# A change to a kernel

A Trainium2 kernel in Tile. Each change is traced through the code before it is run; then its result is given, and at the end why.

## The reference

~~~python
import jax, jax.numpy as jnp
from jax import lax
import numpy as np
D_MODEL = 1024
BATCH = 1
SEQ = 512
DEPTH = 1
N_META = 16
HGRN_DK = 128
HGRN_HEADS = D_MODEL // HGRN_DK
HGRN_DV = D_MODEL // HGRN_HEADS
HGRN_WIDTH = HGRN_HEADS * HGRN_DK
CHUNK = 64
POOL_WINDOWS = (2, 4, 8, 16)
POOL_GROUPS = len(POOL_WINDOWS)
POOL_GROUP_DIM = 128
POOL_WIDTH = POOL_GROUPS * POOL_GROUP_DIM
D_FF = -(-8 * D_MODEL // (3 * 256)) * 256
EPS = 1e-6
SPLIT_SIZES = (HGRN_WIDTH, HGRN_WIDTH, HGRN_HEADS * HGRN_DV, HGRN_HEADS * HGRN_DV,
               POOL_WIDTH, D_MODEL, D_MODEL)
SPLIT_POINTS = tuple(int(v) for v in np.cumsum(SPLIT_SIZES)[:-1])
IN_WIDTH = int(sum(SPLIT_SIZES))
kernel_name = "hgrn2_pool_gated_hybrid"
def rmsnorm(x, g):
    xf = x.astype(jnp.float32)
    y = xf * lax.rsqrt(jnp.mean(xf * xf, axis=-1, keepdims=True) + EPS)
    return (y * g.astype(jnp.float32)).astype(x.dtype)
def hgrn2_chunked(q, k, v, log_f):
    B, L, H, DK = q.shape
    DV = v.shape[-1]
    nc = L // CHUNK
    def to_chunks(t):
        return t.reshape(B, nc, CHUNK, H, t.shape[-1]).transpose(1, 0, 3, 2, 4)
    qc, kc, vc, gc = to_chunks(q), to_chunks(k), to_chunks(v), to_chunks(log_f)
    causal = jnp.tril(jnp.ones((CHUNK, CHUNK), dtype=bool))[None, None, :, :, None]
    def step(S, inp):
        qi, ki, vi, gi = inp
        b = jnp.cumsum(gi, axis=2)
        b_last = b[:, :, -1:, :]
        o_inter = jnp.einsum('bhtd,bhde->bhte', qi * jnp.exp(b), S)
        diff = b[:, :, :, None, :] - b[:, :, None, :, :]
        decay = jnp.exp(jnp.where(causal, diff, -jnp.inf))
        scores = jnp.einsum('bhtd,bhsd,bhtsd->bhts', qi, ki, decay)
        o_intra = jnp.einsum('bhts,bhse->bhte', scores, vi)
        S_new = (jnp.exp(b_last)[:, :, 0, :, None] * S
                 + jnp.einsum('bhsd,bhse->bhde', ki * jnp.exp(b_last - b), vi))
        return S_new, o_inter + o_intra
    S0 = jnp.zeros((B, H, DK, DV), dtype=jnp.float32)
    _, o = lax.scan(step, S0, (qc, kc, vc, gc))
    return o.transpose(1, 0, 3, 2, 4).reshape(B, L, H, DV)
def causal_multiscale_pool(u):
    B, L, _ = u.shape
    uf = u.astype(jnp.float32).reshape(B, L, POOL_GROUPS, POOL_GROUP_DIM)
    cs = jnp.cumsum(uf, axis=1)
    pos = jnp.arange(1, L + 1, dtype=jnp.float32)
    outs = []
    for gi, w in enumerate(POOL_WINDOWS):
        c = cs[:, :, gi]
        shifted = jnp.pad(c, ((0, 0), (w, 0), (0, 0)))[:, :L]
        cnt = jnp.minimum(pos, float(w))[None, :, None]
        outs.append((c - shifted) / cnt - uf[:, :, gi])
    return jnp.stack(outs, axis=2)
def setup_inputs(seed: int = 0) -> dict:
    key = jax.random.key(seed)
    ks = jax.random.split(key, 17)
    f32 = jnp.float32
    def w(k, shape, fan_in):
        return jax.random.normal(k, shape, f32) * (fan_in ** -0.5)
    def gain(k, shape):
        return 1.0 + 0.02 * jax.random.normal(k, shape, f32)
    return {
        "x": jax.random.normal(ks[0], (BATCH, SEQ, D_MODEL), f32),
        "meta_tokens": jax.random.normal(ks[1], (N_META, D_MODEL), f32),
        "norm_mix_g": gain(ks[2], (DEPTH, D_MODEL)),
        "w_in": w(ks[3], (DEPTH, D_MODEL, IN_WIDTH), D_MODEL),
        "lb_raw": 0.5 * jax.random.normal(ks[4], (DEPTH + 1, HGRN_WIDTH), f32),
        "hgrn_norm_g": gain(ks[5], (DEPTH, HGRN_DV)),
        "pool_w": w(ks[6], (DEPTH, POOL_GROUPS, POOL_GROUP_DIM, POOL_GROUP_DIM), POOL_GROUP_DIM),
        "pool_scale": gain(ks[7], (DEPTH, POOL_WIDTH)),
        "w_branch_a": w(ks[8], (DEPTH, HGRN_HEADS * HGRN_DV, D_MODEL), HGRN_HEADS * HGRN_DV),
        "w_branch_b": w(ks[9], (DEPTH, POOL_WIDTH, D_MODEL), POOL_WIDTH),
        "w_out": w(ks[10], (DEPTH, D_MODEL, D_MODEL), D_MODEL),
        "norm_ffn_g": gain(ks[11], (DEPTH, D_MODEL)),
        "w_ffn_gate": w(ks[12], (DEPTH, D_MODEL, D_FF), D_MODEL),
        "w_ffn_up": w(ks[13], (DEPTH, D_MODEL, D_FF), D_MODEL),
        "w_ffn_down": w(ks[14], (DEPTH, D_FF, D_MODEL), D_FF),
        "norm_final_g": gain(ks[15], (D_MODEL,)),
    }
def reference(x, meta_tokens, norm_mix_g, w_in, lb_raw, hgrn_norm_g, pool_w, pool_scale,
              w_branch_a, w_branch_b, w_out, norm_ffn_g, w_ffn_gate, w_ffn_up, w_ffn_down,
              norm_final_g):
    f32 = jnp.float32
    B = x.shape[0]
    meta = jnp.broadcast_to(meta_tokens[None].astype(x.dtype), (B, N_META, D_MODEL))
    h = jnp.concatenate([meta, x], axis=1)
    L = h.shape[1]
    pad = CHUNK - N_META
    lb_all = jnp.cumsum(jax.nn.softmax(lb_raw.astype(f32), axis=0), axis=0)
    def front_pad_heads(t):
        return jnp.pad(t, ((0, 0), (pad, 0), (0, 0))).reshape(B, pad + L, HGRN_HEADS, -1)
    for l in range(DEPTH):
        n = rmsnorm(h, norm_mix_g[l])
        proj = n @ w_in[l]
        zq, zf, zi, zog, zpool, zga, zgb = jnp.split(proj, SPLIT_POINTS, axis=-1)
        lb = lb_all[l]
        q = jax.nn.silu(zq.astype(f32))
        f = lb + (1.0 - lb) * jax.nn.sigmoid(zf.astype(f32))
        k = 1.0 - f
        log_f = jnp.log(f)
        v = zi.astype(f32)
        o = hgrn2_chunked(front_pad_heads(q), front_pad_heads(k),
                          front_pad_heads(v), front_pad_heads(log_f))[:, pad:]
        o = rmsnorm(o, hgrn_norm_g[l]).reshape(B, L, HGRN_HEADS * HGRN_DV)
        y_a = (o * jax.nn.silu(zog.astype(f32))).astype(h.dtype)
        pooled = causal_multiscale_pool(zpool)
        y_b = jnp.einsum('blgc,gcd->blgd', pooled, pool_w[l].astype(f32)).reshape(B, L, POOL_WIDTH)
        y_b = (y_b * pool_scale[l].astype(f32)).astype(h.dtype)
        merged = (jax.nn.sigmoid(zga) * (y_a @ w_branch_a[l])
                  + jax.nn.sigmoid(zgb) * (y_b @ w_branch_b[l]))
        h = h + merged @ w_out[l]
        n2 = rmsnorm(h, norm_ffn_g[l])
        h = h + (jax.nn.silu(n2 @ w_ffn_gate[l]) * (n2 @ w_ffn_up[l])) @ w_ffn_down[l]
    return rmsnorm(h, norm_final_g)[:, N_META:]
_drawn_inputs = setup_inputs
def setup_inputs(seed=0):
    import zlib
    import numpy as np
    out = dict(_drawn_inputs(seed))
    spreads = {}
    factors = {'meta_tokens': 2.872,
     'norm_mix_g': 4.128,
     'lb_raw': 3.059,
     'hgrn_norm_g': 23.577,
     'pool_scale': 22.086,
     'norm_ffn_g': 15.952,
     'norm_final_g': 8.171}
    for name, (base, spread) in spreads.items():
        noise = np.random.default_rng([zlib.crc32(name.encode()), seed]).standard_normal(out[name].shape)
        drawn = base * np.exp(spread * noise) if base else spread * noise
        out[name] = __import__('jax').numpy.asarray(drawn.astype(out[name].dtype))
    for name, factor in factors.items():
        out[name] = (out[name] * factor).astype(out[name].dtype)
    return out
~~~

## The kernel

This version passes the check below. Parts that the changes do not touch are left out, as marked.

~~~python
from contextlib import ExitStack
import concourse.bass as bass
import concourse.tile as tile
from concourse import mybir
from concourse.masks import make_identity
from concourse._compat import with_exitstack
F32 = mybir.dt.float32
F32R = mybir.dt.float32r
I32 = mybir.dt.int32
AF = mybir.ActivationFunctionType
ALU = mybir.AluOpType
AX = mybir.AxisListType
P = 128
D = 1024
T = 512
NM = 16
TT = T + NM
KT = D // P
NH = 8
NG = 4
NC = T // P
POOL = 512
DFF = 2816
# ... lines 24 to 30 stand in the diff
def hybrid_layer(ctx: ExitStack, tc: tile.TileContext, x, meta_tokens, norm_mix_g, w_in, lb_raw,
                 hgrn_norm_g, pool_w, pool_scale, w_branch_a, w_branch_b, w_out, norm_ffn_g,
                 w_ffn_gate, w_ffn_up, w_ffn_down, norm_final_g, out):
    nc = tc.nc
    cst = ctx.enter_context(tc.tile_pool(name="cst", bufs=1))
    wp = ctx.enter_context(tc.tile_pool(name="wp", bufs=3))
    big = ctx.enter_context(tc.tile_pool(name="big", bufs=1))
    g4 = ctx.enter_context(tc.tile_pool(name="g4", bufs=22))
    sm = ctx.enter_context(tc.tile_pool(name="sm", bufs=2))
    psm = ctx.enter_context(tc.tile_pool(name="psm", bufs=5, space=bass.MemoryType.PSUM))
    psh = ctx.enter_context(tc.tile_pool(name="psh", bufs=3, space=bass.MemoryType.PSUM))
    w_in = w_in[0]
    w_branch_a, w_branch_b, w_out = w_branch_a[0], w_branch_b[0], w_out[0]
    w_ffn_gate, w_ffn_up, w_ffn_down = w_ffn_gate[0], w_ffn_up[0], w_ffn_down[0]
    def g4t(name, dt=F32, shape=(P, 1024)):
        return g4.tile(list(shape), dt, tag="g4", name=name)
    def t5(name, cols=T):
        return sm.tile([P, TT], F32, tag="t5", name=name, bufs=8)[:, 0:cols]
    def bank(pool, name):
        return pool.tile([P, 512], F32, tag=pool.name, name=name)
    xt = []
    for c in range(NC):
        t = g4t(f"x{c}")
        xt.append(t)
    xm = g4t("xm")
    gmb = g4t("gmb")
    prow = cst.tile([32, P], F32, name="prow")
    pw = cst.tile([P, 4, P], F32, name="pw")
    def load_x(c):
# ... lines 60 to 78 stand in the diff
            self.src, self.raw, self.parts, self.used = [], [], [], 0
        def add(self, src, kt, cols):
            self.src.append((src, kt, cols))
        def load(self, n):
            while len(self.raw) < min(n, len(self.src)):
                i = len(self.raw)
                src, kt, cols = self.src[i]
                raw = wp.tile([P, kt, cols], F32, tag="wr", name=f"wr{i}")
                nc.sync.dma_start(raw, src.rearrange("(k p) c -> p k c", p=P))
                self.raw.append(raw)
        def split(self, n):
            n = min(n, len(self.src))
            self.load(n)
            while len(self.parts) < n:
                self.high()
                self.low()
        def high(self):
            i = len(self.parts)
            _, kt, cols = self.src[i]
            h = wp.tile([P, kt, cols], F32R, tag="wh", name=f"wh{i}")
            nc.scalar.copy(out=h, in_=self.raw[i])
            self.parts.append([h])
        def low(self):
            i = len(self.parts) - 1
            _, kt, cols = self.src[i]
            l = wp.tile([P, kt, cols], F32R, tag="wl", name=f"wl{i}")
            nc.vector.tensor_sub(l, self.raw[i], f32(self.parts[i][0]))
            self.parts[i].append(l)
        def get(self, ahead=1):
            i = self.used
            self.used += 1
            self.split(i + 1 + ahead)
            self.load(i + 3 + ahead)
            return self.parts[i]
    W = Weights()
    def add_rows(w, rows, c0, cols, kn):
        for r in range(0, rows, kn * P):
            W.add(w[r:r + kn * P, c0:c0 + cols], kn, cols)
    def mm3(ps, sh, sl, mh, ml, first=True, last=True):
        nc.tensor.matmul(ps, sh, mh, start=first, stop=False)
        nc.tensor.matmul(ps, sh, ml, start=False, stop=False)
        nc.tensor.matmul(ps, sl, mh, start=False, stop=last)
    def rstd_of(ss, n, dim, name, rows=P):
        r = sm.tile([P, 4], F32, tag="rstd", name=name, bufs=6)
        nc.gpsimd.tensor_scalar(out=r[:rows, :n], in0=ss[:rows], scalar1=1.0 / dim, scalar2=EPS,
# ... lines 124 to 137 stand in the diff
        add_rows(w_in, D, O_GA + j * 256, 256, 4)
        add_rows(w_branch_a, D, j * 256, 256, 4)
    for half in range(2):
        add_rows(w_out, D, half * 512, 512, 2)
    for j in range(NF // 2):
        add_rows(w_ffn_gate, D, j * 256, 256, 4)
        add_rows(w_ffn_up, D, j * 256, 256, 4)
    for half in range(2):
        add_rows(w_ffn_down, DFF, half * 512, 512, 2)
    nTh = big.tile([P, KT, TT], F32R, tag="bigA", name="nTh")
    nTl = big.tile([P, KT, TT], F32R, tag="bigB", name="nTl")
    def squares(src, rows, name):
        sq = g4t(f"sq_{name}")
        ss = sm.tile([P, 1], F32, tag="ss", name=f"ss_{name}", bufs=4)
        nc.scalar.activation(sq[:rows], src[:rows], AF.Square, accum_out=ss[:rows])
        return rstd_of(ss, 1, D, f"r_{name}", rows)
    def scale_rows(src, r, rows, gb, name):
        n = g4t(f"n_{name}")
        nc.vector.scalar_tensor_tensor(out=n[:rows], in0=src[:rows], scalar=r[:rows, 0:1],
                                       in1=gb[:rows], op0=ALU.mult, op1=ALU.mult)
        return n
    def norm_rows(src, rows, gb, name):
        return scale_rows(src, squares(src, rows, name), rows, gb, name)
    def transposes(n, rows, name, q, pool=psh):
        ps = bank(pool, f"tp_{name}{q}")
        for j in range(4):
            k = 4 * q + j
            nc.tensor.transpose(ps[:, j * P:j * P + rows], n[:rows, k * P:(k + 1) * P],
                                ident[:rows, :rows])
        return ps.rearrange("p (k t) -> p k t", t=P)[:, :, :rows]
    def high_part(v, rows, th, col, q):
        nc.scalar.copy(out=th[:, 4 * q:4 * q + 4, col:col + rows], in_=v)
# ... lines 170 to 187 left out
    nc.sync.dma_start(xm[:NM], meta_tokens)
# ... lines 189 to 191 left out
    par = cst.tile([P, 29], F32, name="par")
    lmx = cst.tile([P, 8], F32, name="lmx")
    le = cst.tile([P, 16], F32, name="le")
    lb = cst.tile([P, 8], F32, name="lb")
    oml = cst.tile([P, 8], F32, name="oml")
    pscale = par[:, 16:20]
    hgain = par[:, 20:21]
    def load_parameters():
        pps = bank(psm, "pps")
        nc.tensor.transpose(pps[:, 0:29], prow[0:29, :], ident[0:29, 0:29])
        nc.vector.tensor_copy(par, pps[:, 0:29])
    def parameters():
# ... lines 204 to 210 left out
        nc.vector.tensor_scalar(out=oml, in0=lb, scalar1=-1.0, scalar2=1.0, op0=ALU.mult, op1=ALU.add)
    NT = lambda k: (nTh[:, k, :], nTl[:, k, :])
    def pair(hs, ls):
        def f(k):
            ts = slice((k % 2) * T, (k % 2 + 1) * T)
            return hs[k // 2][:, ts], ls[k // 2][:, ts]
        return f
    def product(name, mov, nk, done, cuts=((0, T),)):
        pss = [[bank(psm, f"pj_{name}{j}{i}")[:, 0:b - a] for i, (a, b) in enumerate(cuts)] for j in range(2)]
        for k0 in range(0, nk, 4):
            wh, wl = W.get()
            for j in range(2):
                js = slice(j * P, (j + 1) * P)
                for k in range(4):
                    mh, ml = mov(k0 + k)
                    for ps, (a, b) in zip(pss[j], cuts):
                        mm3(ps, wh[:, k, js], wl[:, k, js], mh[:, a:b], ml[:, a:b],
                            k0 + k == 0, k0 + k == nk - 1)
                    yield
                if k0 + 4 == nk:
                    done(j, pss[j])
    CUT = 256
    METAS = ((0, CUT), (CUT, TT))
    oT = [None] * NG
    grp = [None] * NG
    def load_group(g, first=False):
        F, kk, qq = g4t(f"F{g}"), g4t(f"k{g}"), g4t(f"q{g}")
        Fm = sm.tile([P, 2, NM], F32, tag="Fm", name=f"Fm{g}")
        km = sm.tile([P, 2, NM], F32, tag="km", name=f"km{g}")
        vt = big.tile([P, D], F32, tag=f"tok{g}", name=f"v{g}")
        vm = sm.tile([NM, 2 * P], F32, tag="vm", name=f"vm{g}")
        grp[g] = F, kk, qq, Fm, km, vt, vm
        def f_done(hh, ps):
            hd = 2 * g + hh
            p0, p1 = ps
            fv = F[:, hh * T:(hh + 1) * T]
            nc.scalar.activation(fv[:, 0:CUT], p0, AF.Sigmoid)
            nc.scalar.activation(fv[:, CUT:T], p1[:, 0:T - CUT], AF.Sigmoid)
            nc.scalar.activation(Fm[:, hh, :], p1[:, T - CUT:TT - CUT], AF.Sigmoid)
            for t, o in ((fv, kk[:, hh * T:(hh + 1) * T]), (Fm[:, hh, :], km[:, hh, :])):
                nc.vector.tensor_scalar(out=t, in0=t, scalar1=oml[:, hd:hd + 1],
                                        scalar2=lb[:, hd:hd + 1], op0=ALU.mult, op1=ALU.add)
                nc.vector.tensor_scalar(out=o, in0=t, scalar1=-1.0, scalar2=1.0,
                                        op0=ALU.mult, op1=ALU.add)
        if first:
            yield from first_product(f_done)
        else:
            yield from product(f"f{g}", NT, KT, f_done, METAS)
        vT = []
        def v_done(hh, ps):
            t = t5(f"vT{g}{hh}", TT)
            nc.scalar.copy(out=t[:, 0:CUT], in_=ps[0])
            nc.scalar.copy(out=t[:, CUT:TT], in_=ps[1])
            vT.append(t)
        yield from product(f"v{g}", NT, KT, v_done, METAS)
        def q_done(hh, ps):
            sg = t5(f"sgq{g}{hh}")
            nc.scalar.activation(sg, ps[0], AF.Sigmoid)
            nc.vector.tensor_mul(qq[:, hh * T:(hh + 1) * T], ps[0], sg)
        for i, _ in enumerate(product(f"q{g}", NT, KT, q_done)):
            yield
            if i in (4, 5):
                pt = bank(psh, f"pvt{g}{i}")
                for c2 in range(2):
                    for hh in range(2):
                        c = 2 * (i - 4) + c2
                        nc.tensor.transpose(pt[:, c2 * 256 + hh * P:c2 * 256 + (hh + 1) * P],
                                            vT[hh][:, c * P:(c + 1) * P], ident)
                nc.scalar.copy(out=vt[:, (i - 4) * 512:(i - 3) * 512], in_=pt)
            elif i == 6:
                pt = bank(psh, f"pvm{g}")
                for hh in range(2):
                    nc.tensor.transpose(pt[:NM, hh * P:(hh + 1) * P], vT[hh][:, T:TT], ident)
                nc.vector.tensor_copy(vm, pt[:NM, 0:2 * P])
    def first_product(done):
        pss = [[bank(psm, f"pj_f0{j}{i}")[:, 0:b - a] for i, (a, b) in enumerate(METAS)] for j in range(2)]
# ... lines 287 to 289 left out
        warm = bank(psh, "warm")
        for i in range(22):
            nc.tensor.transpose(warm[:, 0:P], ident, ident)
        def hl(v, rows, col, q):
            high_part(v, rows, nTh, col, q)
            low_part(v, rows, nTh, nTl, col, q)
        def part(i, b):
            a, e = METAS[i]
            h, l = W.parts[b]
            for p in range(3):
                for j in range(2):
                    js = slice(j * P, (j + 1) * P)
                    for k in range(4):
                        mh, ml = NT(4 * b + k)
                        nc.tensor.matmul(pss[j][i], (h, l, h)[p][:, k, js], (mh, mh, ml)[p][:, a:e],
                                         start=b == 0 and p == 0 and k == 0, stop=b == 1 and p == 2 and k == 3)
        r0 = squares(xt[0], P, "x0")
        r1 = squares(xt[1], P, "x1")
        n0 = scale_rows(xt[0], r0, P, gmb, "x0")
        n1 = scale_rows(xt[1], r1, P, gmb, "x1")
        hl(transposes(n0, P, "x0", 0), P, 0, 0)
        hl(transposes(n0, P, "x0", 1), P, 0, 1)
        load_parameters()
        W.high()
        W.low()
        hl(transposes(n1, P, "x1", 0), P, P, 0)
        hl(transposes(n1, P, "x1", 1), P, P, 1)
        part(0, 0)
        r2 = squares(xt[2], P, "x2")
        W.high()
        W.low()
        part(0, 1)
        r3 = squares(xt[3], P, "x3")
        rm = squares(xm, NM, "m")
        n2_ = scale_rows(xt[2], r2, P, gmb, "x2")
        n3 = scale_rows(xt[3], r3, P, gmb, "x3")
        nm_ = g4t("n_m")
# ... lines 327 to 334 stand in the diff
            nc.tensor.transpose(tm[:, k, :], nm_[:NM, k * P:(k + 1) * P], ident[:NM, :NM])
# ... lines 336 to 341 stand in the diff
        part(1, 0)
        part(1, 1)
        W.used = 2
        W.load(5)
        for j in range(2):
# ... lines 347 to 427 stand in the diff
            for hh in range(2):
                nc.tensor.transpose(pt[c // 2][:, (c % 2) * 256 + hh * P:(c % 2) * 256 + (hh + 1) * P],
# ... lines 430 to 436 stand in the diff
                nc.tensor.matmul(pU[c // 2][:, (c % 2) * 256 + hh * P:(c % 2) * 256 + (hh + 1) * P],
                                 khT[:, c * 256 + hh * P:c * 256 + (hh + 1) * P],
                                 vt[:, c * 256 + hh * P:c * 256 + (hh + 1) * P], start=True, stop=True)
        for c in range(3):
# ... lines 441 to 453 stand in the diff
            for c2 in range(2):
                c = 2 * cp + c2
# ... lines 456 to 462 stand in the diff
            nc.scalar.activation(sq, po, AF.Square)
            ss = sm.tile([P, 4], F32, tag="oss", name=f"oss{g}_{cp}")
            nc.vector.reduce_sum(ss, sq.rearrange("p (i e) -> p i e", e=P), axis=AX.X)
            r = rstd_of(ss, 4, P, f"or{g}_{cp}")
# ... lines 467 to 473 stand in the diff
            for c in range(4):
                nc.tensor.transpose(pt[:, c * P:(c + 1) * P], on[:, c * 256 + hh * P:c * 256 + (hh + 1) * P], ident)
            nc.scalar.activation(og[:, hh * T:(hh + 1) * T], pt, AF.Copy, scale=hgain)
        oT[g] = og
    ybh, ybl, mB = [None] * 2, [None] * 2, [None] * 4
    pls = [None] * 4
    def pool_sums(i):
        def p_done(j, ps):
            g = 2 * i + j
            win = 2 << g
            p0, p1 = ps
            u = t5(f"u{g}", TT)
            nc.scalar.copy(out=u[:, NM:NM + CUT], in_=p0)
            nc.scalar.copy(out=u[:, NM + CUT:TT], in_=p1[:, 0:T - CUT])
            nc.scalar.copy(out=u[:, 0:NM], in_=p1[:, T - CUT:TT - CUT])
            s, lo = u, 0
            for e in range(g + 1):
                st = 1 << e
                lo2 = lo + st if e < g else NM
                s2 = t5(f"us{g}_{e}", TT)
                nc.vector.tensor_add(s2[:, lo2:TT], s[:, lo2:TT], s[:, lo2 - st:TT - st])
                s, lo = s2, lo2
            pl = t5(f"pl{g}")
            nc.vector.scalar_tensor_tensor(out=pl, in0=s[:, NM:TT], scalar=1.0 / win, in1=u[:, NM:TT],
                                           op0=ALU.mult, op1=ALU.subtract)
            pls[g] = pl
        yield from product(f"p{i}", NT, KT, p_done, METAS)
    def pool_mix(i):
        ybh[i], ybl[i] = g4t(f"ybh{i}", F32R), g4t(f"ybl{i}", F32R)
        for j in range(2):
            g = 2 * i + j
            py = bank(psm, f"py{g}")
            nc.tensor.matmul(py, pw[:, g, :], pls[g], start=True, stop=True)
            yh = ybh[i][:, j * T:(j + 1) * T]
            nc.scalar.activation(yh, py, AF.Copy, scale=pscale[:, g:g + 1])
            nc.vector.scalar_tensor_tensor(out=ybl[i][:, j * T:(j + 1) * T], in0=py,
                                           scalar=pscale[:, g:g + 1], in1=f32(yh),
                                           op0=ALU.mult, op1=ALU.subtract)
            yield
    def gates(name):
        sgs = []
        def done(i, ps):
            sg = t5(f"sg{name}{i}")
            nc.scalar.activation(sg, ps[0], AF.Sigmoid)
            sgs.append(sg)
        return sgs, done
    def branch_b(j):
        sgs, done = gates(f"b{j}")
        yield from product(f"gb{j}", NT, KT, done)
        mB[j] = g4t(f"mB{j}")
        yield from product(f"b{j}", pair(ybh, ybl), 4, lambda i, ps: nc.vector.tensor_mul(
            mB[j][:, i * T:(i + 1) * T], ps[0], sgs[i]))
    yah, yal = [None] * 4, [None] * 4
    def gate_a(j):
        yah[j], yal[j] = g4t(f"yah{j}", F32R), g4t(f"yal{j}", F32R)
        def done(i, ps):
            sg, ya = t5(f"sgo{j}{i}"), t5(f"ya{j}{i}")
            ts = slice(i * T, (i + 1) * T)
            nc.scalar.activation(sg, ps[0], AF.Sigmoid)
            nc.vector.tensor_mul(ya, ps[0], sg)
            nc.vector.tensor_mul(ya, ya, oT[j][:, ts])
            nc.scalar.copy(out=yah[j][:, ts], in_=ya)
            nc.vector.tensor_sub(yal[j][:, ts], ya, f32(yah[j][:, ts]))
        yield from product(f"og{j}", NT, KT, done)
    def chain(*gens):
        for s in gens:
            yield from s
# ... lines 541 to 556 stand in the diff
        sgs, done = gates(f"a{j}")
        yield from product(f"ga{j}", NT, KT, done)
        mh[j], ml[j] = g4t(f"mh{j}", F32R), g4t(f"ml{j}", F32R)
        def a_done(i, ps):
            ts = slice(i * T, (i + 1) * T)
            m = t5(f"m{j}{i}")
            nc.vector.tensor_mul(m, ps[0], sgs[i])
            nc.vector.tensor_add(m, m, mB[j][:, ts])
            nc.scalar.copy(out=mh[j][:, ts], in_=m)
            nc.vector.tensor_sub(ml[j][:, ts], m, f32(mh[j][:, ts]))
        yield from product(f"a{j}", pair(yah, yal), KT, a_done)
    for j in range(4):
        run(merge(j))
    def token_major(nk, st, evac, name, together=3):
        nb = nk // 2
        for half in range(2):
            ps = [bank(psm, f"p{name}{half}_{c}") for c in range(NC)]
            def part(c, b, w):
                for k in range(2):
                    kk = 2 * b + k
                    sh, sl = st(kk)
                    cs = slice(c * P, (c + 1) * P)
                    first, last = kk == 0, kk == nk - 1
                    nc.tensor.matmul(ps[c], sh[:, cs], w[0][:, k, :], start=first, stop=False)
                    nc.tensor.matmul(ps[c], sh[:, cs], w[1][:, k, :], start=False, stop=False)
                    nc.tensor.matmul(ps[c], sl[:, cs], w[0][:, k, :], start=False, stop=last)
            nl = together if half == 1 else 1
            for b in range(nb - nl):
                w = W.get()
                for c in range(NC):
                    part(c, b, w)
            ws = [W.get(min(1, nl - 1 - i)) for i in range(nl)]
            for c in range(NC):
                for i in range(nl):
                    part(c, nb - nl + i, ws[i])
                evac(half, c, ps[c])
    h1, xr = [], []
    for c in range(NC):
        t = g4t(f"xr{c}")
        nc.sync.dma_start(t, x[0, c * P:(c + 1) * P, :])
        xr.append(t)
        h1.append(big.tile([P, D], F32, tag=f"tok{c}", name=f"h1_{c}"))
    gfb = g4t("gfb")
# ... lines 600 to 603 left out
    def ev_out(half, c, ps):
        hs = slice(half * 512, (half + 1) * 512)
        nc.vector.tensor_add(h1[c][:, hs], ps, xr[c][:, hs])
# ... lines 607 to 613 left out
    for j in range(NF // 2):
        sgs = []
        def g_done(i, ps):
            sg = t5(f"sf{j}{i}")
            nc.scalar.activation(sg, ps[0], AF.Silu)
            sgs.append(sg)
        if j == 0:
            ws = [W.get(1 - i) for i in range(2)]
            pss = [bank(psm, f"pj_fg0{i}") for i in range(2)]
            for a in (0, 256):
                if a:
                    to_feature_major(n2[3], P, n2h, n2l, 3 * P, "h3")
                for i in range(2):
                    for k in range(KT):
                        w, cs = ws[k // 4], slice(i * P, (i + 1) * P)
                        mv, lv = N2(k)
                        mm3(pss[i][:, a:a + 256], w[0][:, k % 4, cs], w[1][:, k % 4, cs],
                            mv[:, a:a + 256], lv[:, a:a + 256], k == 0, k == KT - 1)
            for i in range(2):
                g_done(i, [pss[i]])
        else:
            run(product(f"fg{j}", N2, KT, g_done))
        hidh.append(g4t(f"hidh{j}", F32R))
        hidl.append(g4t(f"hidl{j}", F32R))
        def u_done(i, ps):
            ts = slice(i * T, (i + 1) * T)
            hv = t5(f"hv{j}{i}")
            nc.vector.tensor_mul(hv, ps[0], sgs[i])
            nc.scalar.copy(out=hidh[j][:, ts], in_=hv)
            nc.vector.tensor_sub(hidl[j][:, ts], hv, f32(hidh[j][:, ts]))
        run(product(f"fu{j}", N2, KT, u_done))
    gnb = big.tile([P, D], F32, tag="bigA", name="gnb")
    nc.sync.dma_start(gnb, norm_final_g.partition_broadcast(P))
    fss = [cst.tile([P, 2], F32, name=f"fss{c}") for c in range(NC)]
    def ev_down(half, c, ps):
        hs = slice(half * 512, (half + 1) * 512)
        nc.vector.tensor_add(h1[c][:, hs], ps, h1[c][:, hs])
        sq = t5(f"fsq{half}{c}")
        nc.scalar.activation(sq, h1[c][:, hs], AF.Square, accum_out=fss[c][:, half:half + 1])
        if half == 1:
            ss = sm.tile([P, 1], F32, tag="ss", name=f"fs{c}", bufs=4)
            nc.vector.tensor_add(ss, fss[c][:, 0:1], fss[c][:, 1:2])
            r = rstd_of(ss, 1, D, f"fr{c}")
            for q in range(2):
                qs = slice(q * 512, (q + 1) * 512)
                nc.vector.scalar_tensor_tensor(out=h1[c][:, qs], in0=h1[c][:, qs], scalar=r[:, 0:1],
                                               in1=gnb[:, qs], op0=ALU.mult, op1=ALU.mult)
                nc.sync.dma_start(out[0, c * P:(c + 1) * P, qs], h1[c][:, qs])
    token_major(NF, pair(hidh, hidl), ev_down, "d")
_INS = ['x', 'meta_tokens', 'norm_mix_g', 'w_in', 'lb_raw', 'hgrn_norm_g', 'pool_w', 'pool_scale',
        'w_branch_a', 'w_branch_b', 'w_out', 'norm_ffn_g', 'w_ffn_gate', 'w_ffn_up', 'w_ffn_down',
        'norm_final_g']
_OUTS = [((1, 512, 1024), 'float32')]
def kernel(**inputs):
# ... lines 668 to 674 left out
    for name in _INS:
        a = _np.ascontiguousarray(inputs[name])
        arrays[f"in_{name}_dram"] = a
        args.append(nc.dram_tensor(f"in_{name}_dram", a.shape, _mybir.dt.from_np(a.dtype), kind="ExternalInput").ap())
    for i, (shape, dtype) in enumerate(_OUTS):
        dt = _mybir.dt.from_np(_np.dtype(dtype))
        args.append(nc.dram_tensor(f"out_{i}_dram", shape, dt, kind="ExternalOutput").ap())
# ... lines 682 to 686 left out
~~~

## The check

Each version is built for the chip and then run in the instruction-level simulator with its race detector on. The run must end, and the outputs must be finite and agree with the reference within bounds. A version can fail by a data race, a semaphore race, a deadlock, NaN or inf, wrong values, a read of memory that it has not written, or a refusal by the build. The simulator fills memory that was never written with NaN and refuses most reads of bytes that still belong to an earlier tile. Tile gives a tile its slot at its first write; tiles of one tag take their slots in the order in which the code first writes them, while other ready work may be reordered; a deadlock over slots is found when the kernel is built.

## Change 1, to the kernel above

~~~diff
--- before.py
+++ after.py
@@ -24,7 +24,6 @@
 NF = DFF // P
 EPS = 1e-6
 O_Q, O_F, O_I, O_OG, O_P, O_GA, O_GB = 0, 1024, 2048, 3072, 4096, 4608, 5632
-LEVELS = (1, 2, 4, 8, 16, 32, 64)
 def f32(ap):
     return ap.bitcast(F32)
 @with_exitstack
@@ -60,19 +59,21 @@
         nc.sync.dma_start(xt[c], x[0, c * P:(c + 1) * P, :])
     ident = cst.tile([P, P], F32, name="ident")
     make_identity(nc, ident)
-    ones = cst.tile([P, 1], F32, name="ones")
-    nc.gpsimd.memset(ones, 1.0)
     mhalf = cst.tile([P, 4], F32, name="mhalf")
     nc.gpsimd.memset(mhalf, -0.5)
-    mask = cst.tile([P, len(LEVELS), 64], F32, name="mask")
+    mask = cst.tile([P, 7, 64], F32, name="mask")
     nc.gpsimd.memset(mask, 1.0)
-    for li, h in enumerate(LEVELS):
-        m = mask[:, li, :].rearrange("p (b h) -> p b h", h=h)
-        nb = 64 // h
-        nc.gpsimd.affine_select(out=m, in_=m, compare_op=ALU.is_ge, fill=0.0, base=0,
-                                pattern=[[-2 * h, nb], [0, h]], channel_multiplier=1)
-        nc.gpsimd.affine_select(out=m, in_=m, compare_op=ALU.is_ge, fill=0.0, base=h - 1,
-                                pattern=[[2 * h, nb], [0, h]], channel_multiplier=-1)
+    def keep(m, nb, h, step, lo, hi):
+        m = m.rearrange("p (b h) -> p b h", h=h)
+        nc.gpsimd.affine_select(out=m, in_=m, compare_op=ALU.is_ge, fill=0.0, base=-lo,
+                                pattern=[[-step, nb], [0, h]], channel_multiplier=1)
+        nc.gpsimd.affine_select(out=m, in_=m, compare_op=ALU.is_ge, fill=0.0, base=hi,
+                                pattern=[[step, nb], [0, h]], channel_multiplier=-1)
+    keep(mask[:, 0, :], 64, 1, 2, 0, 0)
+    keep(mask[:, 1, :], 64, 1, 2, 0, 0)
+    keep(mask[:, 2, :], 64, 1, 2, 1, 1)
+    for li, h in enumerate((2, 4, 8, 16)):
+        keep(mask[:, 3 + li, :], 64 // h, h, 2 * h, 0, h - 1)
     maski = mask.bitcast(I32)
     class Weights:
         def __init__(self):
@@ -124,14 +125,22 @@
                                 op0=ALU.mult, op1=ALU.add)
         nc.gpsimd.tensor_tensor(out=r[:rows, :n], in0=r[:rows, :n], in1=mhalf[:rows, :n], op=ALU.pow)
         return r
-    for c0 in (O_F, O_I, O_Q, O_P, O_P + 256, O_F + 256, O_I + 256, O_Q + 256):
-        add_rows(w_in, D, c0, 256, 4)
-    for g in range(2):
-        for j in (2 * g, 2 * g + 1):
-            add_rows(w_in, D, O_GB + j * 256, 256, 4)
-            add_rows(w_branch_b, POOL, j * 256, 256, 4)
+    def add_branch_b(j):
+        add_rows(w_in, D, O_GB + j * 256, 256, 4)
+        add_rows(w_branch_b, POOL, j * 256, 256, 4)
+    def add_group(g):
         for o in (O_F, O_I, O_Q):
-            add_rows(w_in, D, o + (g + 2) * 256, 256, 4)
+            add_rows(w_in, D, o + g * 256, 256, 4)
+    add_group(0)
+    for j in range(2):
+        add_rows(w_in, D, O_P + j * 256, 256, 4)
+    add_group(1)
+    add_branch_b(0)
+    add_branch_b(1)
+    add_group(2)
+    add_branch_b(2)
+    add_group(3)
+    add_branch_b(3)
     for j in range(4):
         add_rows(w_in, D, O_OG + j * 256, 256, 4)
     for j in range(4):
@@ -327,8 +336,6 @@
         nc.vector.tensor_scalar(out=nm_[:NM], in0=xm[:NM], scalar1=rm[:NM, 0:1], scalar2=None, op0=ALU.mult)
         hl(transposes(n2_, P, "x2", 0), P, 2 * P, 0)
         hl(transposes(n2_, P, "x2", 1), P, 2 * P, 1)
-        hl(transposes(n3, P, "x3", 0), P, 3 * P, 0)
-        hl(transposes(n3, P, "x3", 1, psm), P, 3 * P, 1)
         mt = g4t("mt")[:, 0:KT * NM].rearrange("p (k t) -> p k t", t=NM)
         tm = bank(psh, "tp_m").rearrange("p (k t) -> p k t", t=NM)[:, 0:KT, :]
         for k in range(KT):
@@ -336,6 +343,8 @@
         nc.vector.tensor_tensor(mt, tm, par[:, 21:29].unsqueeze(2).to_broadcast([P, KT, NM]), ALU.mult)
         nc.scalar.copy(out=nTh[:, :, T:TT], in_=mt)
         nc.vector.tensor_sub(nTl[:, :, T:TT], mt, f32(nTh[:, :, T:TT]))
+        hl(transposes(n3, P, "x3", 0), P, 3 * P, 0)
+        hl(transposes(n3, P, "x3", 1, psm), P, 3 * P, 1)
         parameters()
         W.high()
         W.low()
@@ -347,81 +356,111 @@
             done(j, pss[j])
         mk.__exit__(None, None, None)
         yield
-    def double(Fv, Bv, h, upd_f=True):
-        F4 = Fv.rearrange("p (b two h) -> p b two h", two=2, h=h)
-        B4 = Bv.rearrange("p (b two h) -> p b two h", two=2, h=h)
-        nb = F4.shape[1]
-        tot = F4[:, :, 1, h - 1:h]
-        if h == 1:
-            nc.vector.memset(B4[:, :, 1, :], 1.0)
-            nc.vector.tensor_copy(B4[:, :, 0, :], tot)
-        else:
-            nc.vector.tensor_tensor(B4[:, :, 0, :], B4[:, :, 0, :], tot.to_broadcast([P, nb, h]), ALU.mult)
-        if upd_f:
-            nc.vector.tensor_tensor(F4[:, :, 1, :], F4[:, :, 1, :],
-                                    F4[:, :, 0, h - 1:h].to_broadcast([P, nb, h]), ALU.mult)
+    def halves(ap, h):
+        v = ap.rearrange("p (b two h) -> p b two h", two=2, h=h)
+        return v[:, :, 0, :], v[:, :, 1, :]
+    def totals(t, h, n, out):
+        a, b = halves(t, 1)
+        nc.vector.tensor_mul(out, a[:, :, 0], b[:, :, 0])
+    def widen(t, h, k, q=None):
+        a, b = halves(t, 1)
+        if q is not None:
+            q1 = halves(q, h)[1]
+            nc.vector.tensor_tensor(q1, q1, a.to_broadcast(list(q1.shape)), ALU.mult)
+        k0 = halves(k, h)[0]
+        nc.vector.tensor_tensor(k0, k0, b.to_broadcast(list(k0.shape)), ALU.mult)
     def hgrn(g):
         F, kk, qq, Fm, km, vt, vm = grp[g]
-        B = g4t(f"B{g}")
-        scT = g4t(f"scT{g}")
-        def scaled(h):
-            qt = t5(f"qt{g}_{h}")
-            q4 = qq.rearrange("p (b two h) -> p b two h", two=2, h=h)[:, :, 1, :]
-            F4 = F.rearrange("p (b two h) -> p b two h", two=2, h=h)[:, :, 1, :]
-            nc.vector.tensor_tensor(qt.rearrange("p (b h) -> p b h", h=h), q4, F4, ALU.mult)
-            kt = kk
-            if h > 1:
-                kt = g4t(f"kt{g}_{h}")
-                nc.vector.tensor_mul(kt, kk, B)
-            return qt, kt
-        qk = g4t(f"qk{g}")
-        nc.vector.tensor_mul(qk, qq, kk)
-        nxt = scaled(1)
-        double(F, B, 1)
-        Bm = sm.tile([P, 2, NM], F32, tag="Bm", name=f"Bm{g}")
+        scT, Q, tt = g4t(f"scT{g}"), g4t(f"Q{g}"), g4t(f"tt{g}")
+        tot = {1: F}
+        off = 0
+        for h in (2, 4, 8, 16, 32, 64, 128):
+            tot[h] = tt[:, off:off + 1024 // h]
+            off += 1024 // h
+        nc.vector.tensor_mul(Q, qq, F)
+        M1, M2 = g4t(f"M1{g}").rearrange("p (i c) -> p i c", c=P), g4t(f"M2{g}").rearrange("p (i c) -> p i c", c=P)
+        qe, qo = halves(qq, 1)
+        per = lambda ap: ap.rearrange("p (i b) h -> p i b h", i=8)
+        nc.scalar.copy(out=M1[:, :, 0:64], in_=per(qe)[:, :, :, 0])
+        nc.scalar.copy(out=M1[:, :, 64:P], in_=per(halves(Q, 1)[1])[:, :, :, 0])
+        nc.scalar.copy(out=M2[:, :, 0:64], in_=per(qo)[:, :, :, 0])
+        totals(F, 1, 1024, tot[2])
+        kmf = km.rearrange("p a m -> p (a m)")
+        tm = Fm.rearrange("p a m -> p (a m)")
         for h in (1, 2, 4, 8):
-            double(Fm.rearrange("p a m -> p (a m)"), Bm.rearrange("p a m -> p (a m)"), h, h < 8)
-        nc.vector.tensor_mul(km, km, Bm)
-        yield 6
-        pd = bank(psh, f"pd{g}")
-        for i in range(8):
-            nc.tensor.matmul(pd[:, i:i + 1], qk[:, i * P:(i + 1) * P], ones, start=True, stop=True)
-        for hh in range(2):
-            nc.tensor.transpose(pd[:NM, 8 + hh * P:8 + (hh + 1) * P], km[:, hh, :], ident)
-        nc.vector.tensor_tensor(scT.rearrange("p (i t) -> p i t", t=P),
-                                ident.unsqueeze(1).to_broadcast([P, 8, P]),
-                                pd[:, 0:8].unsqueeze(2).to_broadcast([P, 8, P]), ALU.mult)
-        kmT = sm.tile([NM, 2 * P], F32, tag="kmT", name=f"kmT{g}", bufs=1)
-        nc.vector.tensor_copy(kmT, pd[:NM, 8:8 + 2 * P])
-        Ss = []
-        for li, h in enumerate(LEVELS):
-            qt, kt = nxt
-            ps = bank(psh, f"psc{g}_{h}")
-            for i in range(8):
-                nc.tensor.matmul(ps[:, i * 64:(i + 1) * 64], kt[:, i * P:(i + 1) * P],
-                                 qt[:, i * 64:(i + 1) * 64], start=True, stop=True)
-            if li == 2:
+            widen(tm, h, kmf)
+            if h < 8:
+                t2 = sm.tile([P, 16 // h], F32, tag="tm", name=f"tm{g}_{h}")
+                totals(tm, h, 32 // h, t2)
+                tm = t2
+        yield
+        sc4 = scT.rearrange("p (i c) -> p i c", c=P)
+        for h in (1, 2, 4, 8, 16, 32, 64):
+            Mx = {1: M1, 2: M2}.get(h)
+            if Mx is not None:
+                pss = [bank(psh, f"psc{g}_{h}{i}") for i in range(2)]
+                for i in range(8):
+                    nc.tensor.matmul(pss[i // 4][:, (i % 4) * P:(i % 4 + 1) * P], kk[:, i * P:(i + 1) * P],
+                                     Mx[:, i, :], start=True, stop=True)
+            elif h <= 16:
+                ps = bank(psh, f"psc{g}_{h}")
+                q1 = halves(Q, h)[1].rearrange("p (i b) h -> p i b h", i=8)
+                for i in range(8):
+                    nc.tensor.matmul(ps[:, i * 64:(i + 1) * 64], kk[:, i * P:(i + 1) * P], q1[:, i],
+                                     start=True, stop=True)
+            else:
+                ps = bank(psh, f"psc{g}_{h}")
+                for i in range(8):
+                    for b in range(0, P, 2 * h):
+                        o = i * P + b
+                        nc.tensor.matmul(ps[b:b + h, i * h:(i + 1) * h], kk[:, o:o + h],
+                                         Q[:, o + h:o + 2 * h], start=True, stop=True)
+            if h == 4:
+                pk = bank(psh, f"pkm{g}")
+                for hh in range(2):
+                    nc.tensor.transpose(pk[:NM, hh * P:(hh + 1) * P], km[:, hh, :], ident)
+                kmT = sm.tile([NM, 2 * P], F32, tag="kmT", name=f"kmT{g}", bufs=1)
+                nc.vector.tensor_copy(kmT, pk[:NM, 0:2 * P])
+            if h == 16:
                 pS = bank(psh, f"pS{g}")
                 for hh in range(2):
                     hs = slice(hh * P, (hh + 1) * P)
-                    nc.tensor.matmul(pS[:, hs], kmT[:, hs], vm[:, hs],
-                                     start=True, stop=True)
+                    nc.tensor.matmul(pS[:, hs], kmT[:, hs], vm[:, hs], start=True, stop=True)
                 S = sm.tile([P, 2 * P], F32, tag="S", name=f"S{g}_0", bufs=5)
                 nc.vector.tensor_copy(S, pS[:, 0:2 * P])
-                Ss.append(S)
-            if h < 64:
-                nxt = scaled(2 * h)
-                double(F, B, 2 * h)
+                Ss = [S]
+            widen(tot[h], h, kk, Q)
+            if h > 1:
+                totals(tot[h], h, 1024 // h, tot[2 * h])
+            if h == 1:
+                nc.scalar.copy(out=M2[:, :, 64:P].rearrange("p i (b h) -> p i b h", h=2), in_=per(halves(Q, 2)[1]))
+                for i in range(2):
+                    nc.vector.tensor_tensor(
+                        sc4[:, 4 * i:4 * i + 4, :].rearrange("p i (b two) -> p i two b", two=2),
+                        pss[i].rearrange("p (i two b) -> p i two b", i=4, two=2),
+                        mask[:, 0:2, :].unsqueeze(1).to_broadcast([P, 4, 2, 64]), ALU.mult)
+            elif h == 2:
+                for i in range(2):
+                    o = sc4[:, 4 * i:4 * i + 4, :]
+                    v = pss[i].rearrange("p (i two b) -> p i two b", i=4, two=2)
+                    nc.vector.copy_predicated(
+                        o.rearrange("p i (b two) -> p i b two", two=2)[:, :, :, 1],
+                        maski[:, 2, :].unsqueeze(1).to_broadcast([P, 4, 64]), v[:, :, 0, :])
+                    nc.vector.copy_predicated(
+                        o.rearrange("p i (b two h) -> p i b two h", two=2, h=2)[:, :, :, 1, :],
+                        maski[:, 3, :].rearrange("p (b h) -> p b h", h=2).unsqueeze(1).to_broadcast([P, 4, 32, 2]),
+                        v[:, :, 1, :].rearrange("p i (b h) -> p i b h", h=2))
+            elif h <= 16:
+                li = {4: 4, 8: 5, 16: 6}[h]
+                nc.vector.copy_predicated(
+                    sc4.rearrange("p i (b two h) -> p i b two h", two=2, h=h)[:, :, :, 1, :],
+                    maski[:, li, :].rearrange("p (b h) -> p b h", h=h).unsqueeze(1).to_broadcast([P, 8, 64 // h, h]),
+                    ps.rearrange("p (i b h) -> p i b h", i=8, h=h))
             else:
-                nc.vector.tensor_mul(kk, kk, B)
-                nc.vector.tensor_mul(qq, qq, F)
-            nm = 64 // h
-            o4 = scT.rearrange("p (i b two h) -> p i b two h", i=8, two=2, h=h)[:, :, :, 1, :]
-            nc.vector.copy_predicated(
-                o4,
-                maski[:, li, :].rearrange("p (b h) -> p b h", h=h).unsqueeze(1).to_broadcast([P, 8, nm, h]),
-                ps.rearrange("p (i b h) -> p i b h", i=8, h=h))
-            yield 6
+                for b in range(0, P, 2 * h):
+                    nc.scalar.copy(out=sc4[b:b + h, :, b + h:b + 2 * h],
+                                   in_=ps[b:b + h, 0:8 * h].rearrange("p (i c) -> p i c", i=8))
+            yield
         khT = g4t(f"khT{g}")
         pt = [bank(psh, f"pkt{g}_{i}") for i in range(2)]
         for c in range(3):
@@ -430,7 +469,7 @@
                                     kk[:, hh * T + c * P:hh * T + (c + 1) * P], ident)
         nc.scalar.copy(out=khT[:, 0:512], in_=pt[0])
         nc.scalar.copy(out=khT[:, 512:768], in_=pt[1][:, 0:256])
-        yield 3
+        yield
         pU = [bank(psh, f"pU{g}_{i}") for i in range(2)]
         for c in range(3):
             for hh in range(2):
@@ -441,13 +480,13 @@
             S2 = sm.tile([P, 2 * P], F32, tag="S", name=f"S{g}_{c + 1}", bufs=5)
             for hh in range(2):
                 hs = slice(hh * P, (hh + 1) * P)
-                e = hh * T + (c + 1) * P - 1
+                e = hh * 4 + c
                 nc.vector.scalar_tensor_tensor(
-                    out=S2[:, hs], in0=Ss[c][:, hs], scalar=F[:, e:e + 1],
+                    out=S2[:, hs], in0=Ss[c][:, hs], scalar=tot[128][:, e:e + 1],
                     in1=pU[c // 2][:, (c % 2) * 256 + hh * P:(c % 2) * 256 + (hh + 1) * P],
                     op0=ALU.mult, op1=ALU.add)
             Ss.append(S2)
-        yield 5
+        yield
         on = g4t(f"on{g}")
         for cp in range(2):
             po = bank(psh, f"po{g}_{cp}")
@@ -456,7 +495,7 @@
                 for hh in range(2):
                     dst = po[:, c2 * 256 + hh * P:c2 * 256 + (hh + 1) * P]
                     ts = slice(hh * T + c * P, hh * T + (c + 1) * P)
-                    nc.tensor.matmul(dst, qq[:, ts], Ss[c][:, hh * P:(hh + 1) * P], start=True, stop=False)
+                    nc.tensor.matmul(dst, Q[:, ts], Ss[c][:, hh * P:(hh + 1) * P], start=True, stop=False)
                     nc.tensor.matmul(dst, scT[:, ts], vt[:, c * 256 + hh * P:c * 256 + (hh + 1) * P],
                                      start=False, stop=True)
             sq = t5(f"osq{g}_{cp}")
@@ -467,7 +506,7 @@
             nc.vector.tensor_tensor(on[:, cp * 512:(cp + 1) * 512].rearrange("p (i e) -> p i e", e=P),
                                     po.rearrange("p (i e) -> p i e", e=P),
                                     r[:, 0:4].unsqueeze(2).to_broadcast([P, 4, P]), ALU.mult)
-        yield 6
+        yield
         og = g4t(f"oT{g}")
         for hh in range(2):
             pt = bank(psh, f"pot{g}_{hh}")
@@ -541,16 +580,16 @@
     def run(gen):
         for _ in gen:
             pass
-    def weave(a, b):
-        for n in a:
+    def weave(a, b, n):
+        for _ in a:
             for _ in range(n):
                 next(b, None)
         run(b)
     run(load_group(0, True))
-    weave(hgrn(0), chain(pool_sums(0), pool_sums(1), pool_mix(0), load_group(1)))
-    weave(hgrn(1), chain(pool_mix(1), branch_b(0), branch_b(1), load_group(2)))
-    weave(hgrn(2), chain(branch_b(2), branch_b(3), load_group(3)))
-    weave(hgrn(3), chain(gate_a(0), gate_a(1), gate_a(2)))
+    weave(hgrn(0), chain(pool_sums(0), pool_sums(1), pool_mix(0), load_group(1)), 7)
+    weave(hgrn(1), chain(pool_mix(1), branch_b(0), branch_b(1), load_group(2)), 9)
+    weave(hgrn(2), chain(branch_b(2), load_group(3)), 6)
+    weave(hgrn(3), chain(branch_b(3), gate_a(0), gate_a(1), gate_a(2)), 6)
     run(gate_a(3))
     mh, ml = [None] * 4, [None] * 4
     def merge(j):
~~~

### Trace

1. The hunks in order.
   - `LEVELS` and `ones` go. `mask` keeps its shape [P, 7, 64], built by `keep`.
   - The weight list is re-ordered through `add_group` and `add_branch_b`.
   - In `first_product`, the x3 transposes move behind the meta block (psh and psm banks, `nTh`/`nTl`).
   - `double` becomes `halves`/`totals`/`widen`.
   - `hgrn` uses g4 tiles `scT`, `Q`, `tt`, `M1`, `M2`, an sm tag `tm`, and psh banks `psc`, `pkm`, `pS`.
   - The state update reads `tot[128]`; the output product reads `Q`.
   - `weave` takes n, and `branch_b(3)` moves into the last weave.

2. Masks. `keep(mask[:, 0, :], 64, 1, 2, 0, 0)` keeps p-2b >= 0 and 2b-p >= 0, so p = 2b; slot 1 is the same. Slot 2 has lo = hi = 1, giving p = 2b+1. Slot 3 (h=2) keeps 4b <= p <= 4b+1. Slots 4, 5, 6 serve h = 4, 8, 16, and `li = {4: 4, 8: 5, 16: 6}[h]` matches.

3. Totals. The widths in `tt` are 512, 256, 128, 64, 32, 16, 8, sum 1016 of 1024. Is each written before its read? `totals(F, 1, 1024, tot[2])` runs first. The loop makes `tot[2 * h]` for h = 2 to 64, while h = 1 is skipped by `if h > 1`. `widen(tot[2], ...)` at the second trip reads 512 written columns. At h = 64, `halves` of 16 columns gives 8 products into `tot[128]`. Column hh*4+c is the product over chunk c of head hh, which the old code read from `F` at the chunk end.

4. Recurrence. Before level h, `Q` must hold q times the product from its h-block's start through t, and `kk` must hold k times the product after s to its block's end. At h = 1, Q = qq*F and kk is raw. `widen(F, 1, kk, Q)` multiplies odd Q by even F and even kk by odd F. A middle trip, h = 8, multiplies second-half Q by the first block's total and first-half kk by the second's. After h = 64 both reach across 128 tokens, as `khT` and the inter product with `S` need. The a and b views have a last size of 1, so `to_broadcast` to [P, 512/h, h] is legal.

5. M1 and M2. M1 holds q at even t in columns 0:64 and odd Q in 64:128, copied before the first `widen`. Their products with raw `kk` under p = 2b are the even diagonal and the pair (2b, 2b+1). M2's first half is q at odd t. By h = 2 `kk` is scaled only at even s, so p = 2b+1 still gives the true odd diagonal. M2's second half is written after `widen` at h = 1: destination [P, 8, 32, 2], source `per(halves(Q, 2)[1])` = [P, 8, 32, 2]. Both halves exist before the h = 2 matmuls.

6. Does `scT` have unwritten cells? At h = 1 the two `tensor_tensor` calls write [P, 4, 2, 64] each, covering all 8 x 128 columns with a product or zero. The PSUM source is complete (four 128-column matmuls per bank) and finite, so multiplying by 0.0 makes no NaN. One PSUM input plus one SBUF input is legal. Later predicated copies have three free dims at most and matching shapes: [P,4,64], [P,4,32,2], [P,8,64/h,h].

7. Levels 32 and 64. For h = 32, b takes 0 and 64: the outputs are partitions 0:32 and 64:96, columns i*32, 256 columns in all. For h = 64, b = 0: partitions 0:64, 512 columns. K is 128 everywhere, so one row tile is used, and the column tiles start at legal places. ScalarE reads `ps[b:b + h, 0:8 * h]`, exactly what was written, and puts it at columns b+h to b+2h on the same partitions. Unwritten PSUM quadrants are never read. Every matmul is a closed group with start and stop, so clearing the has_written bits of a zone hurts nothing (the Trainium skill's PSUM page says only bits, not data, are cleared).

8. Is the moving operand `q1[:, i]` = [P, 64/h, h] against a flat 64-column output a danger? Element counts agree (h = 4: 16*4). It is a strided pattern within dims, and partitions come from dim 0. The Trainium skill does not say that ranks must match; this leaves a small doubt about the builder.

9. Meta part. Fm flat is [P, 32]; `t2` widths are 16, 8, 4. At h = 8 the four totals make two pairs, one per head, so heads do not mix. Tag `tm` has two slots; the third `t2` is written from the second while the first has had its last read. `kmT` is made at h = 4 and read at h = 16; `Ss` is set there, before the update.

10. Weight order. Gets run f0 (2 parts, `W.used = 2`), v0, q0, p0, p1, group 1, b(0), b(1), group 2, b(2), group 3, b(3), gates. The list gives `add_group(0)`, two pool blocks, `add_group(1)`, b0, b1, group 2, b2, group 3, b3, OG. Each `branch_b` consumes 2+1 and `add_branch_b` adds 2+1. They agree.

11. Slots in g4 (22). hgrn(g) starts with F, kk, qq, scT, Q, tt, M1, M2 = 8. hgrn(2) starts with oT 2, yb 4, mB 2, total 16. Late it holds at most kk, scT, Q, tt, khT, on, og = 7, plus oT 2, yb 4, mB 3, next group 3 = 19 at most. hgrn(3) starts at oT 3 + yb 4 + mB 3 + 8 = 18, and mB3 comes after M1 and qq have had their last reads. After branch_b(3) the yb tiles are free: mB 4, oT 3, the gate outputs 6 and the 7 working tiles make 20 at most. No stall follows.

12. Slots in psh (3). At h = 1 or 2, two banks; at h = 4, `ps` and `pk`; at h = 16, `ps` and `pS`. No yield falls between write and evacuation, so the other generator adds none inside. For t5 (8), hgrn now uses only `osq`. In pool_sums(1) the peak is three `pl`, u, two sums and the new `pl`, 7. At the first `osq` (70 steps in) pls 2, vT 2, one sg and osq make 6.

13. `weave`: hgrn yields 11 times. 7*11 = 77 of 82 steps, the rest by `run(b)`. The last weave takes 66 of 72, and gate_a(0..2) reads oT 0 to 2, already set. gate_a(3) follows.

14. The `first_product` move: `tm` takes a psh bank, and x3's second half takes the fifth psm bank beside four accumulators, as before, `pps` having been read. `par` is loaded before `mt` reads it. Columns 384:528 are all written before `part(1, 0)`. Do the omitted lines still name `ones` or `LEVELS`? They are not printed; no printed line does.

15. Weighing. Algebra, slots and order hold. The riskiest new access is the partial-partition PSUM read at h = 32, closed by `in_=ps[b:b + h, 0:8 * h]` matching the matmul destination. Remaining doubt lies with the builder's view of the 3-D moving operand. The forecast is a pass.

Verdict before the run: it passes the check (chance of passing: 84 in 100).

### Result

The version passed the check.

## Why change 1 passed

A near version gave wrong values:

~~~text
output 0 (1, 512, 1024): relative error 8.350e-01 (under 2e-2 is asked for); farthest at (0, 366, 496): -11.765498161315918 for 32.49528884887695
~~~

From that version to this one:

~~~diff
--- before.py
+++ after.py
@@ -126,12 +126,20 @@
         nc.gpsimd.tensor_tensor(out=r[:rows, :n], in0=r[:rows, :n], in1=mhalf[:rows, :n], op=ALU.pow)
         return r
-    for c0 in (O_F, O_I, O_Q, O_P, O_P + 256, O_F + 256, O_I + 256, O_Q + 256):
-        add_rows(w_in, D, c0, 256, 4)
-    for g in range(2):
-        for j in (2 * g, 2 * g + 1):
-            add_rows(w_in, D, O_GB + j * 256, 256, 4)
-            add_rows(w_branch_b, POOL, j * 256, 256, 4)
+    def add_branch_b(j):
+        add_rows(w_in, D, O_GB + j * 256, 256, 4)
+        add_rows(w_branch_b, POOL, j * 256, 256, 4)
+    def add_group(g):
         for o in (O_F, O_I, O_Q):
-            add_rows(w_in, D, o + (g + 2) * 256, 256, 4)
+            add_rows(w_in, D, o + g * 256, 256, 4)
+    add_group(0)
+    for j in range(2):
+        add_rows(w_in, D, O_P + j * 256, 256, 4)
+    add_group(1)
+    add_branch_b(0)
+    add_branch_b(1)
+    add_group(2)
+    add_branch_b(2)
+    add_group(3)
+    add_branch_b(3)
     for j in range(4):
         add_rows(w_in, D, O_OG + j * 256, 256, 4)
~~~

The likeliest break was the weight stream. `get` hands out blocks purely by position (`i = self.used`), so the `add_rows` order must equal the consuming order. The change turns the third weave into `chain(branch_b(2), load_group(3))` and puts `branch_b(3)` first in the fourth. The list follows with `add_group(3)` and then `add_branch_b(3)`.

The near version kept the old loop, which for g = 1 adds branch blocks 2 and 3 and only then group 3. Its first 31 parts (group 0, pool, group 1, b0, b1, group 2, b2) agree with the new list. The next 9 parts do not. `load_group(3)` takes 6: both `O_GB` parts of j = 3, the `w_branch_b` part, both `O_F` parts and one `O_I` part. `branch_b(3)` takes the other `O_I` part and both `O_Q` parts.

All are [P, 4, 256], so nothing in shape or space objects, and the stream is aligned again at `O_OG`. Heads 6 and 7 and gate/branch block 3 are then computed from wrong weights: finite values, relative error 8.350e-01. This positional rule comes from the code.

On a chip. No chip run of this version is shown, and a pass in the simulator leaves that open.

The trace in hindsight. Step 10 decided it: it matched consumption with the list through "group 3, b(3), gates" and counted 2+1 parts per branch.

Step 12 is false at "pls 2, vT 2, one sg and osq make 6". After 70 steps, 34 go to the pool work and 32 to the F and v products, leaving 4 in the q product. `q_done` first runs after 12, so no sg exists and the count is 5, still under 8. Its peak of 7 in `pool_sums(1)` is one too high as well: when the last `pl` is written, the earlier of the two sums has had its last read, so 6 tiles are live.

The pass settles step 8's doubt about the 3-D moving operand and step 14's about omitted lines naming `ones` or `LEVELS`, for the build and simulator. Step 14 was the one leaning on left-out lines.

To carry over. When a change moves a generator between interleaved chains and weights are fetched by position, list the blocks in the order they are consumed and compare them with the order they are added, since equal shapes hide a swap.
